# A change to a kernel

A Trainium2 kernel in Tile. Each change is traced through the code before it is run; then its result is given, and at the end why.

## The inputs

From the reference program:

~~~python
D_MODEL = 1024
BATCH = 1
SEQ = 1024
DEPTH = 2
DEC_BATCH = 8
DEC_SEQ = 8
PAST_LEN = 1024
PAGE_SIZE = 128
N_A_LAYERS = DEPTH // 2
N_B_LAYERS = DEPTH - N_A_LAYERS
EPS = 1e-6
A_HEADS = 8
A_DK = 128
A_DV = 128
CONV_W = 4
CHUNK = 64
A_QK_DIM = A_HEADS * A_DK
A_V_DIM = A_HEADS * A_DV
A_CONV_DIM = 2 * A_QK_DIM + A_V_DIM
A_PROJ_DIM = A_CONV_DIM + A_V_DIM + 2 * A_HEADS
B_GROUPS = ((128, 1), (512, 4), (2048, 16))
N_GROUPS = 3
B_HEADS = 16
B_DH = 64
B_KV_HEADS = 4
B_QPK = B_HEADS // B_KV_HEADS
B_BLOCK = 128
MAX_WINDOW = 2048
D_FF = -(-8 * D_MODEL // (3 * 256)) * 256
kernel_name = 'yoco_gated_deltanet_dilated_window_step'
_drawn_inputs = setup_inputs
def setup_inputs(seed: int = 0) -> dict:
    key = jax.random.key(seed)
    ks = jax.random.split(key, 20)
    f32 = jnp.float32
    win_buf = min(MAX_WINDOW, PAST_LEN)
    def nrm(k, shape, scale):
        return jax.random.normal(k, shape, f32) * scale
    dt = jnp.exp(jax.random.uniform(ks[11], (N_A_LAYERS, A_HEADS), f32, math.log(1e-3), math.log(1e-1)))
    return {
        'x_prompt': nrm(ks[0], (BATCH, SEQ, D_MODEL), 1.0),
        'x_sample': nrm(ks[1], (DEC_BATCH, DEC_SEQ, D_MODEL), 1.0),
        'state_conv': nrm(ks[2], (N_A_LAYERS, DEC_BATCH, CONV_W - 1, A_CONV_DIM), 1.0),
        'state_delta': nrm(ks[3], (N_A_LAYERS, DEC_BATCH, A_HEADS, A_DK, A_DV), 0.3),
        'cache_k': nrm(ks[4], (DEC_BATCH, win_buf, B_KV_HEADS, B_DH), 1.0),
        'cache_v': nrm(ks[5], (DEC_BATCH, win_buf, B_KV_HEADS, B_DH), 1.0),
        'norms': 1.0 + nrm(ks[6], (DEPTH, 4, D_MODEL), 0.05),
        'kv_norm': 1.0 + nrm(ks[7], (D_MODEL,), 0.05),
        'a_w_in': nrm(ks[8], (N_A_LAYERS, D_MODEL, A_PROJ_DIM), D_MODEL ** -0.5),
        'a_conv_w': nrm(ks[9], (N_A_LAYERS, CONV_W, A_CONV_DIM), CONV_W ** -0.5),
        'a_log': jnp.log(jax.random.uniform(ks[10], (N_A_LAYERS, A_HEADS), f32, 1.0, 16.0)),
        'a_dt_bias': dt + jnp.log(-jnp.expm1(-dt)),
        'a_o_gain': 1.0 + nrm(ks[12], (N_A_LAYERS, A_DV), 0.05),
        'a_w_out': nrm(ks[13], (N_A_LAYERS, A_V_DIM, D_MODEL), A_V_DIM ** -0.5),
        'b_w_kv': nrm(ks[14], (D_MODEL, 2 * B_KV_HEADS * B_DH), D_MODEL ** -0.5),
        'b_w_q': nrm(ks[15], (N_B_LAYERS, D_MODEL, N_GROUPS * B_HEADS * B_DH), D_MODEL ** -0.5),
        'b_w_o': nrm(ks[16], (N_B_LAYERS, B_HEADS * B_DH, D_MODEL), (B_HEADS * B_DH) ** -0.5),
        'ffn_w_in': nrm(ks[17], (DEPTH, D_MODEL, 2 * D_FF), D_MODEL ** -0.5),
        'ffn_w_out': nrm(ks[18], (DEPTH, D_FF, D_MODEL), D_FF ** -0.5),
    }
def setup_inputs(seed=0):
    import zlib
    import numpy as np
    out = dict(_drawn_inputs(seed))
    spreads = {}
    factors = {}
    for name, (base, spread) in spreads.items():
        noise = np.random.default_rng([zlib.crc32(name.encode()), seed]).standard_normal(out[name].shape)
        drawn = base * np.exp(spread * noise) if base else spread * noise
        out[name] = __import__('jax').numpy.asarray(drawn.astype(out[name].dtype))
    for name, factor in factors.items():
        out[name] = (out[name] * factor).astype(out[name].dtype)
    return out
~~~

## The kernel

This version passes the check below. Parts that the changes do not touch are left out, as marked.

~~~python
import math
import numpy as np
from contextlib import ExitStack, nullcontext
from functools import partial
from itertools import cycle, islice
import concourse.bass as bass
import concourse.tile as tile
from concourse import mybir
from concourse.masks import make_identity
from concourse._compat import with_exitstack
F32 = mybir.dt.float32
F32R = mybir.dt.float32r
# ... lines 13 to 16 left out
PSUM = bass.MemoryType.PSUM
DRAM = bass.MemoryType.DRAM
P = 128
D = 1024
KD = D // P
SP = 1024
DB, DL = 8, 8
SD = DB * DL
T = SP + SD
# ... lines 26 to 32 left out
HC = ((0, 288), (288, 256))
def tok(tt):
    return (tt * P, P) if tt < 8 else (SP, SD)
def merge(*threads):
    done = [[0.0, i, t] for i, t in enumerate(threads)]
# ... lines 38 to 60 left out
class Net:
# ... lines 62 to 66 left out
        self.ps = ctx.enter_context(tc.tile_pool(name="ps", bufs=1, space=PSUM))
# ... lines 68 to 73 left out
    def banks(self, **tags):
        i = 0
        self.tags = {}
        for t, n in tags.items():
            self.tags[t] = cycle(range(i, i + n))
            i += n
# ... lines 80 to 86 left out
    def bank(self, tag):
        return self.ps.tile([P, 512], F32, tag=f"b{next(self.tags[tag])}", name=tag)
    def load_gains(self, norms, kv_norm, raw, bank):
# ... lines 90 to 94 left out
        rows = (nn + 1) * KD
        nc.tensor.transpose(pt[:, :rows], raw[:rows, :P], self.ident[:rows, :rows])
        self.gain = self.const.tile([P, nn + 1, KD], F32, name="gain")
        nc.vector.tensor_copy(self.gain.rearrange("p n k -> p (n k)"), pt[:, :rows])
    def wtile(self, view, shape, gain=None, eng=None):
# ... lines 100 to 107 left out
        hi, lo = v(w[:, 0]), v(w[:, 1])
# ... lines 109 to 111 left out
        nc.scalar.activation(hi, v(raw), AF.Copy)
        self.nsplit += 1
        eng = nc.gpsimd if self.nsplit % 3 else nc.vector
        eng.tensor_sub(lo, v(raw), hi)
        return hi, lo
# ... lines 117 to 125 left out
    def h_tiles(self):
        return tuple(self.hpool.tile([P, KD, T], F32R, tag=n, name=n) for n in ("h_hi", "h_lo"))
    def scale(self, tt, x, grow, xn=None):
# ... lines 129 to 141 left out
    def flipped(self, x, hi, lo, bank):
        nc = self.nc
        p, n = x.shape[0], x.shape[1] // P
        for g in range(0, n, 4):
# ... lines 146 to 149 left out
            s = slice(g, g + 4)
            nc.scalar.activation(hi[:, s], v, AF.Copy)
            nc.vector.tensor_sub(lo[:, s], v, hi[:, s])
# ... lines 153 to 158 left out
        row = self.norms[l, i]
        self.nc.sync.dma_start(g, bass.AP(tensor=row.tensor, offset=row.offset, ap=[[0, P], [1, D]]))
        return g
    def residual(self, tt, y, xin, xout, grow, store=None):
# ... lines 163 to 169 left out
        a, b = slice(0, 768), slice(768, D)
        nc.scalar.activation(y[:, b], y[:, b], AF.Copy, scale=r)
# ... lines 172 to 187 left out
    def stow(self, tt, x, grow):
# ... lines 189 to 192 left out
        self.scale(tt, x, grow, xs[:, half * D:half * D + D])
    def mate(self, tt, bank, tmp):
# ... lines 195 to 203 left out
        for j, x in enumerate((b11, b21, t2, t3, t1, t4, b22)):
# ... lines 205 to 211 left out
    def ffn_in(self, w_in, gs, gd):
        nc, tc = self.nc, self.tc
        with ExitStack() as es:
            fa, fb = self.pool(es, "ffa"), self.pool(es, "ffb")
            def load(n):
                w = (fa, fb)[n % 2].tile([P, KD, 256], F32, name="w")
                c = n % 2 * FF + n // 2 * 256
                for j in (slice(0, 4), slice(4, 8)):
                    nc.sync.dma_start(w[:, j], w_in[j.start * P:j.stop * P, c:c + 256].rearrange("(k p) c -> p k c", p=P))
                return w
            def operands(w):
# ... lines 223 to 236 left out
                for j, x in enumerate((a11, a12, s2, s3, s1, a22, s4)):
# ... lines 238 to 240 left out
            def evac(i, c, x, k, ps, y):
                n0, n = HC[c]
# ... lines 243 to 245 left out
                def done(f, half, j):
                    out = y[:, f, half, n0:n0 + n]
# ... lines 248 to 266 left out
            for blk in range(NF // 2):
                y = self.wide().rearrange("p (f x t) -> p f x t", f=2, x=2)
                for k in range(2):
# ... lines 270 to 278 left out
                    for i, c in ((i, c) for c in range(2) for i in range(7)) if first else ((i, c) for i in range(7) for c in range(2)):
                        if first:
                            next(todo.pop(0))
                        ps, b = self.bank("mm"), self.fast[c][i]
                        seq = [(ws[i][:, u, q], b[v][:, q]) for q in range(4) for u, v in ((0, 0), (0, 1), (1, 0))]
                        for z, (u, v) in enumerate(seq):
# ... lines 285 to 298 left out
    def ffn_out(self, gs, gd, w_out, grow_idx, xin, xout, after, ends=False):
# ... lines 300 to 302 left out
        with ExitStack() as es:
# ... lines 304 to 321 left out
            L, R = slice(0, 512), slice(512, D)
# ... lines 323 to 326 left out
            wxs = [fe.tile([P, 2, 512], F32R, tag="wx", name="wx", bufs=2) for _ in range(2)]
            draw = {12: draws(12)}
            late = [fe.tile([P, D], F32, name=f"we{p}") for p in range(NP - 2, NP)]
            graw0 = [fo.tile([P, 512], F32, tag="graw", name="graw", bufs=GB) for _ in range(GB)]
            draw[0] = draws(0)
            we = [fe.tile([P, D], F32, name=f"we{p}") for p in range(NP - 2)] + late
            def load(j, p, tiles):
                g = graw0.pop(0) if graw0 else fo.tile([P, 512], F32, tag="graw", name="graw", bufs=GB)
                c = slice(tiles[0] * P, tiles[1] * P)
# ... lines 336 to 358 left out
            def step(j, p, tiles, g, w, x):
                for i in range(*tiles):
                    if p == 0:
                        acc[i] = self.bank("acc")
                    c = slice((i - tiles[0]) * P, (i - tiles[0] + 1) * P)
                    for n, (u, v) in enumerate(((0, 0), (1, 0), (0, 1))):
# ... lines 365 to 367 left out
                if j in (0, 1, 4):
# ... lines 369 to 371 left out
                    for n, (a, b) in enumerate(todo):
# ... lines 373 to 389 left out
            def steps(order):
                n, held = 0, None
                for i, x in enumerate(order):
# ... lines 393 to 398 left out
            def part(todo, n):
                for _ in islice(todo, n):
                    yield 1 / n
            todo = steps([(j, p, t) for j in range(7) for t in (((0, 2), (2, 3), (3, 4)) if ends and j == 6 else ((0, 4),)) for p in range(NP)])
            self.banks(acc=6, yd=1)
            for _ in part(todo, 5 * NP):
                pass
            se.close()
            self.banks(acc=6, sm=2)
# ... lines 408 to 414 left out
            def start(tt, _):
# ... lines 416 to 433 left out
            if ends:
                merge(part(todo, 2 * NP), rounds(5, 7))
                for _ in rounds(7, NT):
                    pass
            sw.close()
            if post:
                last, stage = list(TILES), post(es)
                for _ in rounds(5, NT + len(pre)):
# ... lines 442 to 444 left out
    def mixer_weights(self, es, w_out):
        nc = self.nc
        w = []
        for nh in range(2):
            mp = self.pool(es, "mixw")
            w.append([mp.tile([P, KD, 512], F32R, name=f"mw{nh}_{x}") for x in ("hi", "lo")])
        def split():
            with self.tc.tile_pool(name="mixr", bufs=4, side="right", reuse_waits="tile") as rp:
                for k in range(KD):
                    raw = rp.tile([P, D], F32, name="mw_raw")
                    nc.sync.dma_start(raw, w_out[k * P:(k + 1) * P, :])
                    for nh, (hi, lo) in enumerate(w):
                        r = raw[:, nh * 512:nh * 512 + 512]
                        nc.scalar.activation(hi[:, k], r, AF.Copy)
                        nc.vector.tensor_sub(lo[:, k], r, hi[:, k])
# ... lines 460 to 463 left out
    def mixer_out(self, mp, w, oT, grow_idx, xin, xout, after, late=False):
        nc = self.nc
        grow = self.gain_rows(*grow_idx, mp)
        def load(tt):
# ... lines 468 to 470 left out
            for k in (slice(0, KD - 1), slice(KD - 1, KD)) if late and tt == PAIRS[0] else (slice(0, KD),):
# ... lines 472 to 475 left out
        def product(tt, s, y, nh, ks=range(KD), ps=None):
            p = tok(tt)[1]
            c = slice(nh * 512, nh * 512 + 512)
            whi, wlo = w[nh]
            ps = ps or self.bank("mm")
            for k in ks:
                seq = ((s[:, k, :P], whi), (s[:, k, P:], whi), (s[:, k, :P], wlo)) if tt < 8 else ((s[:, k, :2 * p], whi), (s[:, k, :2 * p], wlo))
                for i, (a, b) in enumerate(seq):
# ... lines 484 to 495 left out
        for i, nh in [(i, nh) for i in range(NT - 2) for nh in range(2)] + [(i, nh) for nh in range(2) for i in (NT - 2, NT - 1)]:
# ... lines 497 to 506 left out
            if nh == 0 and i and i - 1 in y and i < NT - 1:
                settle(i - 1)
                m = after[1](PAIRS[i - 2]) if i > 1 else ()
                for _ in islice(m, 4):
                    pass
            else:
                for _ in m:
# ... lines 514 to 521 left out
XW = 3 + SP + DB * (3 + DL)
CW = XW - 3
class Gdn:
# ... lines 525 to 571 left out
    def gdn(self, first, w_in, conv_w, a_log, dt_bias, o_gain, state_conv, state_delta, conv_p, conv_s, delta_p, delta_s,
# ... lines 573 to 575 left out
        on = self.dram.tile([H, P, T], F32, name="on")
        with ExitStack() as es:
            self.h_pool(es, side="right")
            hh = self.h_tiles()
            self.banks(mm=2, A=2, B=2, C=2)
# ... lines 581 to 643 left out
    def gdn_proj(self, col, h, w_in):
        nc = self.nc
        hi, lo = h
# ... lines 647 to 649 left out
        for n0, n in CHUNKS:
            if n0 == 0 and i + 1 < len(self.cols):
                self.ahead = load(self.cols[i + 1])
            ps = self.bank("mm")
            i_ = 0
            for k in range(KD):
                for a, b in ((w[0], hi), (w[0], lo), (w[1], hi)):
                    nc.tensor.matmul(ps[:, :n], a[:, k, :], b[:, k, n0:n0 + n], start=i_ == 0, stop=i_ == 23)
# ... lines 658 to 660 left out
            yield n0, n, ps
    def gdn_gates(self, heads, dp, h, w_in, on, oT, last, room=()):
        nc = self.nc
        for hd in heads:
# ... lines 665 to 670 left out
            for x in self.gdn_proj((3 * H + hd) * P, h, w_in):
                if x:
                    n0, n, ps = x
                    nc.scalar.activation(f[:, n0:n0 + n], ps[:, :n], AF.Silu)
                    if hd != last["hd"]:
                        nc.gpsimd.tensor_tensor(f[:, n0:n0 + n], f[:, n0:n0 + n], o[:, n0:n0 + n], op=ALU.mult)
# ... lines 677 to 679 left out
    def gdn_dense(self, hd, dp, h, w_in, cv, hist, last, qkv):
        nc = self.nc
        for x in range(3):
            tl = x * H + hd
            xr = dp.tile([P, XW], F32, name="xr")
            xd = xr[:, 3 + SP:XW].rearrange("p (b j) -> p b j", j=3 + DL)
            nc.gpsimd.memset(xr[:, 0:3], 0.0)
            nc.vector.tensor_copy(xd[:, :, 0:3], hist[:, tl].rearrange("p (b j) -> p b j", j=3))
            for y in self.gdn_proj(tl * P, h, w_in):
                if y:
                    n0, n, ps = y
                    a1 = min(n0 + n, SP)
                    nc.scalar.activation(xr[:, 3 + n0:3 + a1], ps[:, :a1 - n0], AF.Copy)
                    if n0 + n > SP:
                        nc.scalar.activation(xd[:, :, 3:], ps[:, a1 - n0:n].rearrange("p (b l) -> p b l", l=DL), AF.Copy)
                yield 1 / 72
            nc.gpsimd.tensor_copy(last[:, tl, 0:3], xr[:, SP:SP + 3])
# ... lines 697 to 699 left out
            nc.scalar.activation(yc, xr[:, 0:CW], AF.Copy, scale=w(0))
# ... lines 701 to 703 left out
            nc.scalar.activation(f[:, :SP], yc[:, :SP], AF.Silu)
            yd = bass.AP(tensor=yc.tensor, offset=yc.offset + SP + 3, ap=[list(yc.ap[0]), [3 + DL, DB], [1, DL]])
            nc.scalar.activation(f[:, SP:T].rearrange("p (b l) -> p b l", l=DL), yd, AF.Silu)
            nc.sync.dma_start(qkv[hd, x], f)
    def gdn_conv_rows(self, dp, last, conv_p, conv_s):
        nc = self.nc
        for i in range(6):
# ... lines 711 to 715 left out
            c = slice(i * 512, i * 512 + 512)
# ... lines 717 to 719 left out
    def gdn_stats(self, cp, dp, m, h, w_in, a_log, dt_bias, slot):
        nc = self.nc
        hi, lo = h
# ... lines 723 to 732 left out
        for n0, n in CHUNKS:
            ps = self.bank("mm")
            i = 0
            for k in range(KD):
                for b in (hi, lo):
                    nc.tensor.matmul(ps[:, :n], wv[:, k, :], b[:, k, n0:n0 + n], start=i == 0, stop=i == 15)
                    i += 1
            nc.scalar.activation(bd[:16, n0:n0 + n], ps[:16, :n], AF.Copy)
            nc.vector.tensor_add(bd[:16, n0:n0 + n], bd[:16, n0:n0 + n], ps[64:80, :n])
# ... lines 742 to 756 left out
        for s, rows in ((slice(0, 8), P), (slice(8, 9), SD)):
            nc.vector.tensor_copy(braw[:rows, s], pv[:rows, s, 0])
            nc.vector.tensor_tensor(x[:rows, s], pv[:rows, s, 1], ab[:rows, 1][:, None, :].to_broadcast([rows, s.stop - s.start, H]), op=ALU.add)
# ... lines 760 to 762 left out
        nc.scalar.activation(t, t, AF.Exp, scale=-1.0)
# ... lines 764 to 787 left out
        rows = self.rpool.tile([P, D], F32, tag="raw", name="gcrows", bufs=self.rb)[:72, :P]
        nc.vector.tensor_copy(rows, pg[:72, :P])
        c["gcd"] = self.dram.tile([72, P], F32, name="gcd")
        nc.sync.dma_start(c["gcd"], rows)
# ... lines 792 to 800 left out
    def gdn_prep(self, v, wk, slot, m, st, qkv):
        nc = self.nc
        ident, hd = self.ident, v["hd"]
        def small(name, bufs=2):
            return wk.tile([P, NT], F32, tag=name, name=name, bufs=bufs)
        bc = lambda col, s, rows=P, n=P: col[:rows, s][:, :, None].to_broadcast([rows, s.stop - s.start, n])
        rowsof = lambda c0: P if c0 < 8 else SD
        half = self.mhalf[:, :NT]
        def tpose(src):
            for c0, c1 in GR:
                ps = self.bank("A")
                for c in range(c0, c1):
                    t0, p = tok(c)
                    nc.tensor.transpose(ps[:p, (c - c0) * P:(c - c0 + 1) * P], src[:, t0:t0 + p], ident)
                n = rowsof(c0)
                yield slice(c0, c1), n, ps[:n, :(c1 - c0) * P].rearrange("p (c d) -> p c d", d=P)
# ... lines 817 to 832 left out
        for s, n, ps in tpose(kT):
# ... lines 834 to 836 left out
        for c0, c1 in GR:
            n = rowsof(c0)
            for e in range(c0, c1):
                nc.vector.scalar_tensor_tensor(aT[:n, e, :n], aT[:n, e, :n], st["gc"][:n, e, hd:hd + 1], m["low" if n == P else "low8"],
                                               op0=ALU.subtract, op1=ALU.min)
# ... lines 842 to 851 left out
        N0 = wk.tile([P, NT, 32], F32, tag="n0", name="n0")
        nc.gpsimd.memset(Nc[64:, 8], 0.0)
        nc.vector.tensor_copy(Dc, m["I16"][:, None, :].to_broadcast([P, NT, 16]))
        for c0, c1 in GR:
            s, n, k = slice(c0, c1), rowsof(c0), c1 - c0
            for a in range(0, k, 2):
# ... lines 858 to 864 left out
                d = slice(c0 + a, c0 + a + j)
# ... lines 866 to 870 left out
        for r in range(0, P, 32):
            q = slice(r, r + 32)
# ... lines 873 to 875 left out
        for s, n in ((slice(0, 8), P), (slice(8, 9), SD)):
            nc.vector.tensor_add(Nc[:n, s], N0[:n, s, :16], N0[:n, s, 16:])
        yield 0.02
        for s, n, ps in tpose(qT):
# ... lines 880 to 894 left out
            row = wk.tile([P, NT, 16], F32, tag="row", name="row", bufs=2)
# ... lines 896 to 901 left out
        for _ in vals:
            pass
        Dx = slot("Dx", bufs=2)
        for s, n in ((slice(0, 8), P), (slice(8, 9), SD)):
# ... lines 906 to 922 left out
        def products(lhsT, rhs, evac):
            for c0 in (0, 4):
# ... lines 925 to 927 left out
                evac(slice(c0, c0 + 4), ps[:, :, 0])
# ... lines 929 to 939 left out
        yield from products(Dx, Y, lambda c, ps: nc.scalar.activation(X[:, c], ps, AF.Copy, scale=-1.0))
# ... lines 941 to 948 left out
        ps = self.bank("B").rearrange("p (c j) -> p c j", j=64)
# ... lines 950 to 953 left out
        ps = self.bank("B").rearrange("p (c j) -> p c j", j=64)
        for c in range(8):
            nc.tensor.matmul(ps[:64, c], N[64:, c, :64], Dx[64:, c, 64:], start=True, stop=True)
        nc.scalar.activation(Dx[:64, :8, 64:], ps[:64], AF.Copy, scale=-1.0)
        v.update(kdec=kdec, vs=vs, aT=aT, bcol=bcol, rq=rq, T2=Dx)
    def gdn_scan(self, v, wk, slot, m, st, og, qkv, delta_p, delta_s, on, oT):
# ... lines 960 to 963 left out
        bc = lambda col, s, rows=P, n=P: col[:rows, s][:, :, None].to_broadcast([rows, s.stop - s.start, n])
        parts = ((slice(0, 8), P), (slice(8, 9), SD))
        def rtile(name, bufs=2):
# ... lines 967 to 975 left out
        S = None
        def decode():
            sd, kq = [], []
            for g in range(2):
# ... lines 980 to 984 left out
                for x, f in ((0, kT), (1, qT)):
                    nc.gpsimd.tensor_tensor(kqm[:, :, x], f[:, None, SP:T].to_broadcast([P, 4, SD]), q8, op=ALU.mult)
# ... lines 987 to 995 left out
            nc.scalar.activation(t[SD:], p1[SD:, :P], AF.Copy, scale=gam[SD:, 8, hd:hd + 1])
# ... lines 997 to 1000 left out
            nc.scalar.activation(u[:SD], p2[:SD, :P], AF.Copy, scale=bcol[:SD, 8:9])
# ... lines 1002 to 1007 left out
            for g in range(2):
                b4 = slice(4 * g, 4 * g + 4)
# ... lines 1010 to 1015 left out
            for g in range(2):
                b4 = slice(4 * g, 4 * g + 4)
# ... lines 1018 to 1024 left out
        for c in range(8):
# ... lines 1026 to 1038 left out
            nc.scalar.activation(u, p2[:, :P], AF.Copy, scale=bcol[:, c:c + 1])
# ... lines 1040 to 1042 left out
            So, S = S, rtile("S")
# ... lines 1044 to 1049 left out
            if c:
                nc.tensor.matmul(p4[:, P:2 * P], qT[:, t0:t0 + P], So, start=True, stop=True)
                t = rtile("t1")
                nc.scalar.activation(t, p4[:, P:2 * P], AF.Copy, scale=gam[:, c, hd:hd + 1])
# ... lines 1054 to 1058 left out
        for _ in dec:
# ... lines 1060 to 1077 left out
        for c0, c1 in GR:
# ... lines 1079 to 1087 left out
            else:
                nc.scalar.activation(ot[:, t0:t0 + n], ps[:, :n], AF.Copy, scale=og)
            yield 0.02
        if "gate" in v:
            nc.scalar.dma_start(oT[hd], ot[:, :T])
        else:
            nc.sync.dma_start(on[hd], ot[:, :T])
G = 3
NKV, QPK, DH = 4, 4, 64
DIL = (1, 4, 16)
WIN = (128, 512, 2048)
SLOPE = [[2.0 ** (-8.0 * (g * 16 + h + 1) / 48) for h in range(16)] for g in range(G)]
SLOPE = [[float(np.float32(x)) for x in r] for r in SLOPE]
FAR = 1e30
DCOL = 1176
def decode_bias():
    a = np.arange(256)
    g2a = 256 * (a // 128) + 16 * ((a % 128) // 8) + a % 8
    b = np.arange(264)
    cols = ((1, 512 + np.arange(256)), (2, g2a), (1, 768 + np.arange(264)), (0, 896 + np.arange(136)),
            (2, 512 + 16 * (b // 8) + b % 8))
    out = np.empty((P, DCOL), np.float32)
    r = np.arange(P)
    head, l = 4 * (r // 32) + r % 4, (r % 32) // 4
    n = 0
    for g, t in cols:
        dist = (1024 + l)[:, None] - t[None, :]
        ok = (dist >= 0) & (dist <= WIN[g]) & (dist % DIL[g] == 0)
        s = np.asarray(SLOPE[g], np.float32)[head]
        out[:, n:n + len(t)] = np.where(ok, -s[:, None] * dist.astype(np.float32), np.float32(-FAR))
        n += len(t)
    return out
class Attn:
    def kv_weights(self, w_kv):
        nc = self.nc
        ws = []
        for k in range(0, KD, 2):
            raw = self.rpool.tile([P, 2, 512], F32, tag="raw", name="raw", bufs=self.rb)
            nc.sync.dma_start(raw, w_kv[k * P:(k + 2) * P, :].rearrange("(k p) c -> p k c", p=P))
            w = self.wpool.tile([P, 2, 2, 512], F32R, tag="w", name="w", bufs=self.wb)
            for x in range(2):
                g = self.gain[:, 8, k + x:k + x + 1]
                nc.scalar.activation(w[:, 0, x], raw[:, x], AF.Copy, scale=g)
                nc.vector.scalar_tensor_tensor(w[:, 1, x], raw[:, x], g, w[:, 0, x], op0=ALU.mult, op1=ALU.subtract)
            ws.append((w[:, 0], w[:, 1]))
        return ws
    def kv_proj(self, tt, h, w, kv, outs):
        nc = self.nc
        kc, vc, ks, vs = outs
        hi, lo = h[:2]
        t0, p = tok(tt)
        c = slice(t0, t0 + p)
        ps = self.bank("mm")
        i = 0
        for k in range(KD):
            whi, wlo = (x[:, k % 2] for x in w[k // 2])
            for a, b in ((hi, whi), (lo, whi), (hi, wlo)):
                nc.tensor.matmul(ps[:p], a[:, k, c], b, start=i == 0, stop=i == 23)
                i += 1
        o = self.rpool.tile([P, D], F32, tag="raw", name="kv_o", bufs=self.rb)[:, :768].rearrange("p (k x d) -> p x k d", k=NKV, x=3)
        for x in range(3):
            c = x // 2 * 256
            nc.scalar.activation(o[:p, x], ps[:p, c:c + 256].rearrange("p (k d) -> p k d", d=DH), AF.Copy)
        nc.sync.dma_start(kv[t0:t0 + p].rearrange("p k x d -> p (k x d)"), o.rearrange("p x k d -> p k x d")[:p])
        kd, vd = (kc[t0:t0 + p], vc[t0:t0 + p]) if tt < 8 else (ks, vs)
        for x, dst in ((0, kd), (2, vd)):
            nc.sync.dma_start(dst.rearrange("p (k d) -> p k d", d=DH), o[:p, x])
    def attn_prompt(self, ap, bp, h, w_q, kv, qd, st, oT):
        nc = self.nc
        dist = bp.tile([P, G, 256], F32, name="dist", bufs=1)
        for g, d in ((0, 1), (1, 4)):
            nc.gpsimd.iota(dist[:, g], pattern=[[d, 256]], base=-d * P, channel_multiplier=-d, allow_small_or_imprecise_dtypes=True)
            nc.gpsimd.affine_select(out=dist[:, g], in_=dist[:, g], pattern=[[-1, 256]], base=P, channel_multiplier=1,
                                    compare_op=ALU.is_ge, fill=-FAR)
            nc.gpsimd.affine_select(out=dist[:, g], in_=dist[:, g], pattern=[[1, 256]], base=0, channel_multiplier=-1,
                                    compare_op=ALU.is_ge, fill=-FAR)
        d2 = dist[:, 2, :P]
        nc.gpsimd.iota(d2, pattern=[[16, P]], base=0, channel_multiplier=-16, allow_small_or_imprecise_dtypes=True)
        nc.gpsimd.affine_select(out=d2, in_=d2, pattern=[[-1, P]], base=0, channel_multiplier=1, compare_op=ALU.is_ge, fill=-FAR)
        nc.gpsimd.affine_select(out=d2.rearrange("p (c i) -> p c i", c=2), in_=d2.rearrange("p (c i) -> p c i", c=2),
                                pattern=[[64, 2], [0, 64]], base=63, channel_multiplier=-1, compare_op=ALU.is_ge, fill=-FAR)
# ... lines 1169 to 1174 stand in the diff
            if i < n:
                ts.append(self.q_proj(units[i], bp, v, h, w_q, qd))
            if i == 2:
                self.spread_rows(ap, *v["spread"])
            if 0 < i <= n:
                ts.append(self.attend(units[i - 1], push, bp, v, kv, dist, i == n))
            if i > 1 and i % 6 == 1:
                last = self.combine(units[i - 2][0], ap, v, oT, st)
                ts += [last] if i < n else []
            merge(*ts)
        return last
# ... lines 1186 to 1212 stand in the diff
                at = ((g * NKV + kv_) * 2 + pr) * SD
                nc.sync.dma_start(qd[:, at:at + SD], t)
        v[u] = qs
    def load_kv(self, kv_, g, bp, kv):
        nc = self.nc
        d = DIL[g]
        t = bp.tile([P, 8, 3, DH], F32, name="kvt", bufs=1)
        w = 3 * DH
        def src(first, *dims):
            return bass.AP(tensor=kv.tensor, offset=kv.offset + kv_ * w + first * NKV * w, ap=[[n * NKV * w, s] for n, s in dims] + [[1, w]])
        if g == 0:
            parts = [(t, src(0, (1, P), (P, 8)))]
        elif g == 1:
            parts = [(t[:, c::2], src(4 * P * c, (4, P), (1, 4))) for c in range(2)]
        else:
            parts = [(t[64 * c:64 * c + 64], src(c, (16, 64), (2, 8))) for c in range(2)]
        for dst, x in parts:
            nc.sync.dma_start(dst.rearrange("p j x d -> p j (x d)"), x)
        vh = bp.tile([P, 8, 2, DH], F32R, name="vh")
        nc.scalar.activation(vh[:, :, 0], t[:, :, 2], AF.Copy)
        nc.vector.tensor_sub(vh[:, :, 1], t[:, :, 2], vh[:, :, 0])
        kh = bp.tile([P, SP], F32R, name="kh")
        kl = bp.tile([P, SP], F32R, name="kl")
        for b in range(2):
            ps = self.bank("tr")
            for j in range(4):
                nc.tensor.transpose(ps[:, j * P:(j + 1) * P], t[:, 4 * b + j, 0:2].rearrange("p x d -> p (x d)"), self.ident)
            s = slice(b * 512, b * 512 + 512)
            nc.scalar.activation(kh[:, s], ps, AF.Copy)
            nc.vector.tensor_sub(kl[:, s], ps, kh[:, s])
        return kh, kl, vh
    def attend(self, u, push, bp, v, kv, dist, last):
        nc = self.nc
        kv_, g, pr = u
        if not v.get("kv"):
            v["kv"] = self.load_kv(kv_, g, bp, kv)
        if pr == 0:
            v["now"] = v["kv"]
        stat = bp.tile([P, 2, 2, 8], F32, name="stat")
        x = (u, v.pop(u), v["now"], dist, stat)
        for b in range(8):
            if pr and b == 3 and not last:
                v["kv"] = self.load_kv(kv_ + g // 2, (g + 1) % G, bp, kv)
            for _ in push((x, b)):
                yield 1 / 30
        if last:
            for i in range(4):
                for _ in push(None):
                    pass
    @staticmethod
    def span(g, b):
        first = b == 0 if g == 0 else b % 2 == 0 if g == 1 else True
        return (b, 1) if first else (b - 1, 2)
    def scores(self, i, _, ap, bp, v, st):
        nc = self.nc
        ((kv_, g, pr), qs, (kh, kl, vh), dist, stat), b = i
        kb, nk = self.span(g, b)
        n = nk * P
# ... lines 1271 to 1278 stand in the diff
            nc.vector.tensor_tensor_reduce(out=s[:, a, :n], in0=ps[:, a, :n], in1=dist[:, g, bo:bo + n], scale=-SLOPE[g][kv_ * 4 + pr * 2 + a],
                                           scalar=FAR, op0=ALU.add, op1=ALU.min, accum_out=m)
            nc.scalar.activation(s[:, a, :n], s[:, a, :n], AF.Exp, bias=m, scale=-1.0, accum_out=stat[:, 1, a, b:b + 1])
        return s
    def rest(self, i, p, ap, bp, v, st):
        return p
    def flip(self, i, p, ap, bp, v, st):
        nc = self.nc
        ((kv_, g, pr), qs, kvs, dist, stat), b = i
        nk = self.span(g, b)[1]
        pt = self.bank("tr").rearrange("p (j a q) -> p j a q", j=2, a=2)
        for j in range(nk):
            for a in range(2):
                nc.tensor.transpose(pt[:, j, a], p[:, a, j * P:(j + 1) * P], self.ident)
        ph = bp.tile([P, 2, 2, P], F32R, name="ph", bufs=3)
        pl = bp.tile([P, 2, 2, P], F32R, name="pl", bufs=3)
        nc.scalar.activation(ph[:, :nk], pt[:, :nk], AF.Copy)
        nc.vector.tensor_sub(pl[:, :nk], pt[:, :nk], ph[:, :nk])
        return ph, pl
    def outputs(self, i, parts, ap, bp, v, st):
        nc = self.nc
        ((kv_, g, pr), qs, (kh, kl, vh), dist, stat), b = i
        k0, nk = self.span(g, b)
        if b == 0:
            v["o", kv_, pr, g] = ap.tile([P, SP], F32, tag="og", name="og", bufs=7)
        if b % 2 == 0:
            v["po"] = self.bank("o").rearrange("p (b a q) -> p b a q", b=2, a=2)
        o, po = v["o", kv_, pr, g], v["po"]
        ph, pl = parts
        seq = [(vh[:, k0 + j, u], x[:, j]) for j in range(nk) for u, x in ((0, ph), (0, pl), (1, ph))]
        for j, (w, x) in enumerate(seq):
            nc.tensor.matmul(po[:64, b % 2], w, x, start=j == 0, stop=j == len(seq) - 1)
        if b % 2:
            for a in range(2):
                rows = o[64 * a:64 * a + 64]
                if g == 0:
                    dst = rows[:, (b - 1) * P:(b + 1) * P].rearrange("p (b q) -> p b q", b=2)
                elif g == 1:
                    dst = rows.rearrange("p (b q r) -> p r b q", b=2, r=4)[:, b // 2]
                else:
                    dst = rows.rearrange("p (q r) -> p r q", r=16)[:, 2 * (b - 1):2 * (b + 1)]
                x = po[:64, :, a]
                if g == 2:
                    x = x.rearrange("p b (c q) -> p b c q", c=2)
                    dst = dst.rearrange("p (b c) q -> p b c q", b=2)
                if a:
                    nc.vector.tensor_copy(dst, x)
                else:
                    nc.scalar.activation(dst, x, AF.Copy)
        if b == 7:
            pst = self.bank("tr")
            nc.tensor.transpose(pst[:32, :P], stat.rearrange("p x a b -> p (x a b)"), self.ident)
            row = bp.tile([32, P], F32, name="srow")
            nc.vector.tensor_copy(row, pst[:32, :P])
            for x in range(2):
                nc.sync.dma_start(st[kv_, g, 2 * pr:2 * pr + 2, x].rearrange("a (b q) -> a b q", q=P), row[16 * x:16 * x + 16])
    def spread_rows(self, ap, heads, blk, ws):
        nc = self.nc
        for t in (heads.bitcast(F32), blk, ws.bitcast(F32)):
            nc.vector.memset(t, 0.0)
        two = ap.tile([64, 4], F32, name="ctwo", bufs=1)
        nc.vector.tensor_reduce(two, self.ident[:64, :64].rearrange("p (x a c) -> p a x c", x=2, c=8), axis=AX.XY, op=ALU.add)
        nc.vector.tensor_copy(heads[:64], two[:, :, None].to_broadcast([64, 4, DH]))
        nc.vector.tensor_reduce(blk[:64], self.ident[:64, :64].rearrange("p (x c) -> p c x", c=8), axis=AX.X, op=ALU.add)
    def combine(self, kv_, ap, v, oT, st):
        nc = self.nc
        R = 32
        yield 0.7 if kv_ < NKV - 1 else 0.01
        t = ap.tile([R, G, 2, P], F32, name="mst", tag="mst", bufs=2)
        for g, d in enumerate(DIL):
            n = P // d
            for a in range(4):
                src = st[kv_, g, a]
                nc.sync.dma_start(t[8 * a:8 * a + 8, g].rearrange("p x (r i) -> p (x r) i", r=d),
                                  bass.AP(tensor=src.tensor, offset=src.offset, ap=[[n, 8], [SP // d, 2 * d], [1, n]]))
        yield 0.05
        def nat(x, g):
            return t[:, g, x].rearrange("p (r i) -> p i r", r=DIL[g])
        def tmp(name):
            return ap.tile([R, P], F32, name=name, tag=name, bufs=1)
        M = tmp("cm")
        v3 = lambda y, g: y.rearrange("p (i r) -> p i r", r=DIL[g])
        nc.vector.tensor_tensor(v3(M, 1), v3(t[:, 0, 0], 1), nat(0, 1), op=ALU.min)
        nc.vector.tensor_tensor(v3(M, 2), v3(M, 2), nat(0, 2), op=ALU.min)
        w = ap.tile([R, G, P], F32, name="cw", bufs=1)
        for g in range(G):
            nc.vector.tensor_tensor(v3(w[:, g], g), v3(M, g), nat(0, g), op=ALU.subtract)
# ... lines 1366 to 1374 left out
        for g in range(G):
# ... lines 1376 to 1381 left out
        for g in range(G):
            o = [v.pop(("o", kv_, pr, g)) for pr in range(2)]
            for h in range(2):
                c = slice(512 * h, 512 * h + 512)
# ... lines 1386 to 1388 left out
                for pr in range(2):
                    f = self.bank("tr")
                    nc.tensor.matmul(f, heads[:, 2 * pr:2 * pr + 2].rearrange("p a d -> p (a d)"), r.rearrange("p c i -> p (c i)"), start=True, stop=True)
                    nc.vector.tensor_tensor(o[pr][:, c], o[pr][:, c], f, op=ALU.mult)
                    yield 0.0125
                    if g:
                        eng = nc.vector if pr and kv_ == NKV - 1 else nc.gpsimd
                        eng.tensor_add(acc[pr][:, c], acc[pr][:, c], o[pr][:, c])
                        yield 0.0125
            acc = acc if g else o
        for pr in range(2):
            (nc.sync if kv_ < NKV - 1 else nc.gpsimd).dma_start(oT[kv_ * 2 + pr, :, :SP], acc[pr])
    def attn_decode(self, es, kv, qd, cache_k, cache_v, dbias, oT):
        nc, tc = self.nc, self.tc
        ip, dp = (es.enter_context(tc.tile_pool(name=n, bufs=2, side="right", reuse_waits="tile")) for n in ("deci", "dec"))
        def load(src, x, nm, n, b):
            t = ip.tile([P, 7, 256], F32, name=nm, bufs=n)
            o = src.offset + b * 1024 * 256
            for i in range(2):
                nc.sync.dma_start(t[:, i], bass.AP(tensor=src.tensor, offset=o + i * 256 * 256, ap=[[16 * 256, 16], [256, 8], [1, 256]]))
            nc.sync.dma_start(t[:, 2:6], bass.AP(tensor=src.tensor, offset=o + 512 * 256, ap=[[256, P], [256 * P, 4], [1, 256]]))
            nc.sync.dma_start(t[:DL, 6].rearrange("p (k d) -> p k d", d=DH), kv[SP + b * DL:SP + (b + 1) * DL, :, x])
# ... lines 1411 to 1414 left out
        qb = ip.tile([P, G, 2, DB, 2, DL, 4], F32, name="qb", bufs=1)
        nc.gpsimd.memset(qb.rearrange("p g j b k l q -> p (g j b k l q)"), 0.0)
        qt = ip.tile([P, G, NKV, 2, SD], F32, name="qt", bufs=1)
        nc.sync.dma_start(qt.rearrange("p g k r t -> p (g k r t)"), qd)
        for k in range(NKV):
            for p in range(4):
                a = p % 2
                k2 = k % 2
                for g in range(G):
# ... lines 1424 to 1431 left out
        def keys(b, _):
# ... lines 1433 to 1440 left out
        def values(b, pt):
# ... lines 1442 to 1444 left out
            if b % 4 == 3:
                for kv_ in range(NKV):
                    for a in range(2):
                        k = kv_ % 2
                        src = po[-1][64 * k:64 * k + 64, :, kv_ // 2, 32 * k:32 * k + 32].rearrange("p b (l h a) -> p a h b l", l=DL, a=2)[:, a]
                        for h in range(2):
                            nc.vector.tensor_copy(oo[64 * a:64 * a + 64, 2 * kv_ + h, b - 3:b + 1], src[:, h])
        yield
        push = stream(keys, lambda b, kt: self.dec_probs(b, dp, kt, qb, bias), lambda b, s: s, flips, values)
        for b in (*range(DB), None, None, None, None):
            for _ in push(b):
                pass
            yield 1 / 12
        nc.sync.dma_start(oT[:, :, SP:T].rearrange("k p t -> p k t"), oo.rearrange("p k b l -> p k (b l)"))
    def dec_keys(self, dp, kc):
# ... lines 1460 to 1462 left out
        for j in range(2):
            for i0, i1 in ((0, 4), (4, 7)):
                ps = self.bank("tr")
# ... lines 1466 to 1474 left out
    def dec_probs(self, b, dp, kt, qb, bias):
        nc = self.nc
        b1, b2, b3 = self.bank("s1"), self.bank("s2"), self.bank("s3")
        st = dp.tile([P, 4], F32, name="dst")
# ... lines 1479 to 1488 left out
        for i, (ps, c0, n) in enumerate(((b1, 0, 512), (b2, 512, 400), (b3, 912, 264))):
            nc.vector.tensor_tensor_reduce(out=s[:, c0:c0 + n], in0=ps[:, :n], in1=bias[:, c0:c0 + n], scale=-1.0, scalar=FAR,
# ... lines 1491 to 1493 left out
        nc.scalar.activation(s, s, AF.Exp, bias=m[:, 0:1], scale=-1.0, accum_out=m[:, 1:2])
# ... lines 1495 to 1501 left out
    def dec_flips(self, dp, s):
        nc = self.nc
        pt = dp.tile([P, 7, P], F32, name="dpt")
        src = (256, 384, 0, 128, 512, 640, 768)
        for i0, i1 in ((0, 4), (4, 7)):
            ps = self.bank("tr")
            for i in range(i0, i1):
                p = P if i < 6 else DL
                nc.tensor.transpose(ps[:p, (i - i0) * P:(i - i0 + 1) * P], s[:, src[i]:src[i] + p], self.ident)
# ... lines 1511 to 1521 left out
class Trunk(Net, Gdn, Attn):
    def run(self, a, dbias, outs):
        nc, tc = self.nc, self.tc
        yp, ys, conv_p, delta_p, kcp, vcp, conv_s, delta_s, kcs, vcs = outs
        self.norms = a["norms"]
        def dram(name, shape):
            return self.dram.tile(shape, F32, name=name)
        def rows(p, s):
            return lambda tt: p[tt * P:(tt + 1) * P, :] if tt < 8 else s
        def scratch(name):
            t = dram(name, [T, D])
            return rows(t[:SP], t[SP:T])
        x0 = rows(a["x_prompt"][0], a["x_sample"].rearrange("b l d -> (b l) d"))
        x1, x2, x3 = (scratch(n) for n in ("x1", "x2", "x3"))
        x4 = rows(yp[0], ys.rearrange("b l d -> (b l) d"))
        oT = dram("oT", [KD, P, T])
        def first(h, room, banks):
            grow = room()[:, :D]
            def load(tt, _):
                x = room()[:tok(tt)[1], :D]
                nc.sync.dma_start(x, x0(tt))
                if tt == 0:
                    self.gain_rows(0, 0, None, g=grow)
                return self.scale(tt, x, grow, room()[:, :D])
            staged(range(NT), load, lambda tt, xn: self.turn(tt, xn, h, banks[tt % len(banks)]))
            self.load_gains(a["norms"], a["kv_norm"], room(), banks[0])
        em, mw = ExitStack(), []
        def tail():
            w, split = self.mixer_weights(em, a["a_w_out"][0])
            mw.extend(w)
            return split
        self.gdn(first, a["a_w_in"][0], a["a_conv_w"][0], a["a_log"][0], a["a_dt_bias"][0], a["a_o_gain"][0],
                 a["state_conv"][0], a["state_delta"][0], conv_p[0, 0], conv_s[0], delta_p[0, 0], delta_s[0], oT, tail)
        def into(gain, box):
            def scale(tt, x):
                if not box:
                    box.extend(self.h_tiles())
                    box.append(gain and self.gain_rows(*gain, self.rpool, "pre"))
                return self.scale(tt, x, box[2])
            return scale, lambda tt, xn: self.turn(tt, xn, box[:2], "sm")
        def fast(gain):
            box = []
            def stow(tt, x):
                if not box:
                    box.append(self.gain_rows(*gain, self.rpool, "pre"))
                self.stow(tt, x, box[0])
            def mate(tt):
                if tt in (4, 5, 8):
                    return self.mate(tt, "sm", lambda: self.rpool.tile([P, D], F32, tag="raw", name="sums", bufs=self.rb))
                return ()
            return stow, mate
        gs, gd = dram("gs", [NF // 2, P, 7, 512]), dram("gd", [NF, P, SD])
        with ExitStack() as eh:
            h2 = []
            with ExitStack() as ef:
                self.fast = []
                self.fast_pool(ef)
                with em as es:
                    mixer = self.mixer_out(self.mixer_pool(es), mw, oT, (0, 1), x0, x1, fast((0, 2)), late=True)
                    next(mixer)
                    self.weights(es, 3, 1)
                    self.banks(mm=4, sm=4)
                    merge(mixer)
                with ExitStack() as es:
                    self.fast_pool(ef)
                    self.banks(mm=6, sm=2)
                    self.ffn_in(a["ffn_w_in"][0], gs, gd)
            kv = dram("kv", [T, NKV, 3, DH])
            qd = dram("qd", [P, G * NKV * 2 * SD])
            flat = lambda t: t.rearrange("b t k d -> (b t) (k d)")
            kv_outs = [flat(t) for t in (kcp, vcp, kcs, vcs)]
            def after():
                self.h_pool(eh, side="right")
                def proj(es):
                    self.wpool, self.wb = self.pool(es, "ffkv"), 4
                    self.banks(mm=6, sm=2)
                    w = self.kv_weights(a["b_w_kv"])
                    return lambda tt: self.kv_proj(tt, h2, w, kv, kv_outs)
                return into(None, h2), proj
            self.ffn_out(gs, gd, a["ffn_w_out"][0], (0, 3), x1, x2, after)
            ea, ed = ExitStack(), ExitStack()
            ap = ea.enter_context(tc.tile_pool(name="att", bufs=2, reuse_waits="tile"))
            with ExitStack() as es:
                self.weights(es, 2, 2)
                bp = es.enter_context(tc.tile_pool(name="unit", bufs=2, reuse_waits="tile"))
                self.banks(mm=2, sc=2, tr=2, o=2)
                rest = self.attn_prompt(ap, bp, h2, a["b_w_q"][0], kv, qd, dram("st", [NKV, G, 4, 2, SP]), oT)
        with ea:
            decode = self.attn_decode(ed, kv, qd, a["cache_k"], a["cache_v"], dbias, oT)
            next(decode)
            self.banks(tr=3, s1=1, s2=1, s3=1, o=2)
            merge(rest, islice(decode, 3))
        self.fast = []
        with ExitStack() as ef:
            with ExitStack() as es:
                mp = self.mixer_pool(es)
                w, split = self.mixer_weights(es, a["b_w_o"][0])
                with ed:
                    mixer = self.mixer_out(mp, w, oT, (1, 1), x2, x3, fast((1, 2)))
                    def ahead():
                        yield 0.6
                        next(mixer)
                    merge(decode, split, ahead())
                self.fast_pool(ef)
                self.weights(es, 3, 1)
                self.banks(mm=4, sm=4)
                merge(mixer)
            with ExitStack() as es:
                self.fast_pool(ef)
                self.banks(mm=6, sm=2)
                self.ffn_in(a["ffn_w_in"][1], gs, gd)
        self.ffn_out(gs, gd, a["ffn_w_out"][1], (1, 3), x3, x4, lambda: ((), None), ends=True)
@with_exitstack
def tile_yoco_step(ctx, tc, *aps):
    args = dict(zip(_INS, aps))
    dbias, outs = aps[len(_INS)], aps[len(_INS) + 1:]
    ctx.enter_context(tc.nc.allow_non_contiguous_dma(reason="strided rows of weights, states and caches"))
    Trunk(ctx, tc).run(args, dbias, outs)
_INS = ['x_prompt', 'x_sample', 'state_conv', 'state_delta', 'cache_k', 'cache_v', 'norms', 'kv_norm', 'a_w_in', 'a_conv_w',
        'a_log', 'a_dt_bias', 'a_o_gain', 'a_w_out', 'b_w_kv', 'b_w_q', 'b_w_o', 'ffn_w_in', 'ffn_w_out']
_OUTS = [(1, 1024, 1024), (8, 8, 1024), (1, 1, 3, 3072), (1, 1, 8, 128, 128), (1, 1024, 4, 64), (1, 1024, 4, 64),
         (1, 8, 3, 3072), (1, 8, 8, 128, 128), (8, 8, 4, 64), (8, 8, 4, 64)]
def kernel(**inputs):
    import concourse.bacc as _bacc
    import concourse.tile as _tile
    from concourse.bass_utils import run_bass_kernel_spmd as _run
    nc = _bacc.Bacc("TRN2", target_bir_lowering=False, num_devices=1)
    arrays, args = {}, []
    for name in _INS + ["decode_bias"]:
        x = np.ascontiguousarray(inputs[name]) if name in inputs else decode_bias()
        arrays[f"in_{name}_dram"] = x
        args.append(nc.dram_tensor(f"in_{name}_dram", x.shape, mybir.dt.from_np(x.dtype), kind="ExternalInput").ap())
    for i, shape in enumerate(_OUTS):
        args.append(nc.dram_tensor(f"out_{i}_dram", shape, F32, kind="ExternalOutput").ap())
    with _tile.TileContext(nc) as tc:
        tile_yoco_step(tc, *args)
    r = _run(nc, [arrays], core_ids=[0])
    return tuple(r.results[0][f"out_{i}_dram"] for i in range(len(_OUTS)))
~~~

## The check

Each version is built for the chip and then run in the instruction-level simulator with its race detector on. The run must end, and the outputs must be finite and agree with the reference within bounds. A version can fail by a data race, a semaphore race, a deadlock, NaN or inf, wrong values, a read of memory that it has not written, or a refusal by the build. The simulator fills memory that was never written with NaN and refuses most reads of bytes that still belong to an earlier tile. Tile gives a tile its slot at its first write; tiles of one tag take their slots in the order in which the code first writes them, while other ready work may be reordered; a deadlock over slots is found when the kernel is built. The race detector takes semaphore waits and drains, with what follows from them, as order. Queue order serves between TensorE's matmuls and transposes, except in the row-tile case below; on another engine it does not order a compute instruction's write after an earlier compute instruction's read, whatever the distance. It also counts as data races, when nothing orders them, two engines on one PSUM bank and 32-partition quadrant, reads included; two matmuls from different row tiles of one tiling mode into one bank and quadrant; and two Pool instructions in which different Q7 cores both read or both write the same 16 partitions, the cores being counted from each operand's start partition. A wait on an engine's compute instruction covers its earlier compute instructions. Most reads of SBUF or PSUM bytes last written under another tensor's name are refused, padding included.

## Change 1, to the kernel above

~~~diff
--- before.py
+++ after.py
@@ -1169,6 +1169,10 @@
         units = [(kv_, g, pr) for kv_ in range(NKV) for g in range(G) for pr in range(2)]
         v = {"spread": (ap.tile([P, 4, DH], F32R, name="cheads", bufs=1), ap.tile([P, 8], F32, name="cblk", bufs=1), ap.tile([P, G, P], F32R, name="cws", bufs=1))}
         n = len(units)
+        v["over"] = bp.tile([P, n], F32, name="over", bufs=1)
+        for i, (kv_, g, pr) in enumerate(units):
+            for a in range(2):
+                nc.gpsimd.memset(v["over"][64 * a:64 * a + 64, i:i + 1], 0.125 / SLOPE[g][kv_ * 4 + pr * 2 + a])
         push = stream(*(partial(f, ap=ap, bp=bp, v=v, st=st) for f in (self.scores, self.rest, self.flip, self.rest, self.outputs)))
         for i in range(n + 2):
             ts = []
@@ -1186,27 +1190,25 @@
     def q_proj(self, u, bp, v, h, w_q, qd):
         nc = self.nc
         kv_, g, pr = u
-        hi, lo = h[:2]
+        h_hi, h_lo = h[:2]
         col = g * 1024 + (kv_ * 4 + pr * 2) * DH
         w = self.wtile(w_q[:, col:col + P].rearrange("(k p) c -> p k c", p=P), [P, KD, P], gain=self.gain[:, 4], eng=nc.gpsimd)
         d = DIL[g]
-        qs = [bp.tile([P, SP], F32R, tag=f"qs{a}", name="qs") for a in range(2)]
+        qs = bp.tile([P, 2, SP], F32R, name="qs")
+        c = v["over"][:, ((kv_ * G + g) * 2 + pr):][:, :1]
         for n0, n in CHUNKS:
             ps = self.bank("mm")
             i = 0
             for k in range(KD):
-                for a, b in ((w[0], hi), (w[0], lo), (w[1], hi)):
+                for a, b in ((w[0], h_hi), (w[0], h_lo), (w[1], h_hi)):
                     nc.tensor.matmul(ps[:, :n], a[:, k, :], b[:, k, n0:n0 + n], start=i == 0, stop=i == 23)
                     i += 1
                 yield 1 / 24
             a1 = min(n0 + n, SP) - n0
-            for a in range(2):
-                src = ps[64 * a:64 * a + 64, :a1].rearrange("p (i r) -> p i r", r=d)
-                def dst(rows):
-                    return qs[a][rows].rearrange("p (r i) -> p i r", r=d)[:, n0 // d:(n0 + a1) // d, :]
-                c = 0.125 / SLOPE[g][kv_ * 4 + pr * 2 + a]
-                nc.scalar.activation(dst(slice(0, 64)), src, AF.Copy, scale=c)
-                nc.vector.scalar_tensor_tensor(dst(slice(64, 128)), src, c, dst(slice(0, 64)), op0=ALU.mult, op1=ALU.subtract)
+            src = ps[:, :a1].rearrange("p (i r) -> p i r", r=d)
+            hi, lo = (qs[:, x].rearrange("p (r i) -> p i r", r=d)[:, n0 // d:(n0 + a1) // d, :] for x in range(2))
+            nc.scalar.activation(hi, src, AF.Copy, scale=c)
+            nc.vector.scalar_tensor_tensor(lo, src, c, hi, op0=ALU.mult, op1=ALU.subtract)
             if n0 + n > SP:
                 t = bp.tile([P, SD], F32, name="qdt")
                 nc.scalar.activation(t, ps[:, a1:n], AF.Copy, scale=0.125)
@@ -1271,8 +1273,9 @@
         bo = P if (nk == 1 and g < 2) else 0
         ps = self.bank("sc").rearrange("p (a k) -> p a k", a=2)
         for a in range(2):
-            for j, k in enumerate((kh, kl)):
-                nc.tensor.matmul(ps[:, a, :n], qs[a][:, b * P:(b + 1) * P], k[:, kb * P:kb * P + n], start=j == 0, stop=j == 1)
+            rows = slice(64 * a, 64 * a + 64)
+            for j, (x, k) in enumerate(((0, kh), (1, kh), (0, kl))):
+                nc.tensor.matmul(ps[:, a, :n], qs[rows, x, b * P:(b + 1) * P], k[rows, kb * P:kb * P + n], start=j == 0, stop=j == 2)
         s = bp.tile([P, 2, 256], F32, name="s", bufs=4)
         for a in range(2):
             m = stat[:, 0, a, b:b + 1]
~~~

### Trace

1. The hunks, in order.
- Hunk 1 (`attn_prompt`): adds tile `over`, [128, 24] F32, pool `bp`, bufs=1. Adds 48 GpSimd memsets, each on 64 partitions and one column.
- Hunk 2a (`q_proj`): renames `hi, lo` to `h_hi, h_lo`. Tags `qs0`, `qs1` ([128, 1024] each) become one tag `qs`, [128, 2, 1024] F32R. The scale `c` becomes a [128, 1] column of `over`.
- Hunk 2b (`q_proj`): the PSUM evacuation of bank tag `mm` goes from two ScalarE plus two VectorE instructions on 64 partitions to one of each on 128 partitions.
- Hunk 3 (`scores`): per head `a`, two matmuls with 128 contraction rows become three with 64 rows, `rows = slice(64 * a, 64 * a + 64)`. The output stays `ps[:, a, :n]` of bank tag `sc`.

2. The memsets. `n = len(units)` = 4·3·2 = 24. Trip i=0, unit (0,0,0): a=0 writes `over[0:64, 0]`, a=1 writes `over[64:128, 0]`. Trip i=13, unit (2,0,1): heads 2·4+2+a = 10, 11. Trip i=23, unit (3,2,1): heads 14, 15, inside the 16 slopes. All 128 × 24 elements are written under the name `over` before `q_proj` is traced, so no unwritten read arises. GpSimd writes SBUF here, which is legal, and the start partitions are 0 and 64.

3. Do the memsets race on the Q7 cores? The check counts cores from each operand's start partition. The a=0 memset has cores 0 to 3 on partitions 0 to 63. The a=1 memset has cores 0 to 3 on partitions 64 to 127. Across trips, a given 16 partitions of `over` are always written by the same core, since each half keeps its start. The neighbours on the engine, the `iota` and `affine_select` on `dist`, start at partition 0, so partitions 64 to 79 belong to core 4 there and to core 0 in an a=1 memset. The tiles and bytes differ. The check counts this partition overlap when nothing orders the two; whether anything orders them cannot be settled from the printed lines, so it stays an open possibility, not a finding.

4. The index of `c`. `units` runs kv_, then g, then pr, so unit (kv_, g, pr) sits at (kv_·3+g)·2+pr. That is the expression in `v["over"][:, ((kv_ * G + g) * 2 + pr):][:, :1]`. Unit (0,0,1) gives 1, (2,0,1) gives 13, (3,2,1) gives 23. Partitions 0 to 63 of `ps` hold head a=0 and 64 to 127 head a=1, as the old `ps[64 * a:64 * a + 64]` shows, and `over` follows the same split. The scale is right.

5. The evacuation operands. `nc.scalar.activation(hi, src, AF.Copy, scale=c)` reads PSUM, takes an F32 [128, 1] scale from SBUF and writes SBUF. `nc.vector.scalar_tensor_tensor(lo, src, c, hi, ...)` has one tensor input in PSUM, one in SBUF, and a pointer scalar. The SBUF inputs `c` and `hi` both start at partition 0, and so does the output. Both engines read one bank, but the VectorE instruction reads `hi`, so it waits on the ScalarE instruction that writes it. The later `qdt` copy reads the same bank on ScalarE, and Tile serializes two engines on one bank within a tensor. This place closes.

6. Coverage and slots of `qs`. `CHUNKS` is left out. The slices `n0 // d:(n0 + a1) // d` are unchanged, and each chunk now fills all 128 partitions of both `qs[:, 0]` and `qs[:, 1]`, the same columns as before. Space per partition was 2 tags × 2 bufs × 4096 B = 16384 B and is now 2 × 8192 B = 16384 B, plus 96 B before padding for `over`. At trip i, `q_proj(units[i])` and `attend(units[i - 1])` hold two tiles; the slot depth was 2 per tag and is still 2, with the same lifetimes, so no new slot wait appears.

7. Values of the scores. `o` is written with `c = x // 2 * 256`, so x=0 and x=1 both hold K. The transpose of `t[:, 4 * b + j, 0:2]` therefore puts K on rows 0 to 63 and again on rows 64 to 127 of `kh` and `kl`. For a=1, `qs[64:128, x]` meets `k[64:128]`, the second copy. The sum is hi·kh + lo·kh + hi·kl; only lo·kl is dropped, as in `((w[0], h_hi), (w[0], h_lo), (w[1], h_hi))`. Both operands start on the same partition. `start=j == 0` for a=1 clears the bank's bits after group a=0 is complete, and leaves its data. The arithmetic holds.

8. Placement in PSUM. `self.bank("sc")` is one [128, 512] F32 tile, 2 KiB per partition, one bank. `banks(mm=2, sc=2, tr=2, o=2)` gives `sc` tags b2 and b3. The view `"p (a k) -> p a k", a=2` puts a=0 at columns 0 to 255 and a=1 at columns 256 to 511 of that bank. Both outputs span 128 partitions, as the stationary operand has 128 columns, so all four quadrants are written by each head.

9. The matmuls by hand. First trip, unit (0,0,0), b=0: `span` gives (0, 1), n=128. Matmuls 1 to 3 use `qs[0:64, x, 0:128]` and `k[0:64, 0:128]` and write columns 0 to 127. Matmuls 4 to 6 use `qs[64:128, x, 0:128]` and `k[64:128, 0:128]` and write columns 256 to 383 of the same bank. For b=1, n=256: columns 0 to 255 and 256 to 511 of the other bank. Last trip, unit (3,2,1), b=7: n=128, the same pattern. The Trainium skill, TensorE: Matmul & The Clock Gate, states that the row of the tile position follows the operands' start partition and that matmuls in distinct row groups run concurrently. So a=0 is the row tile at 0 and a=1 the row tile at 64, both 64 rows by 128 columns, one tiling mode.

10. Is anything placed between matmul 3 and matmul 4? The loop `for a in range(2)` issues the six back to back. The readers, `tensor_tensor_reduce(... in0=ps[:, a, :n] ...)`, come in a later loop, so no wait on another engine falls between the groups. The two groups write disjoint columns and share no data. Tile gives two TensorE instructions queue order only, and the check does not accept queue order across row tiles. The Trainium skill, PSUM — Partial Sum Buffer, states that different row tiles may not use one bank at once, that software has to synchronize them, and that such writes into one bank and quadrant raised the collision error. Before the change both heads used 128 rows from partition 0, a single row tile, where queue order served. The new pair is unordered on every call of `scores`.

11. Weighing. Steps 2 and 4 to 7 show no refusal, unwritten read, slot deadlock or wrong value. The Pool question of step 3 is only possible, and would be a data race as well. The conflict of step 10 does not depend on the schedule: it is met at the first `scores` call, unit (0,0,0), b=0, when the row tile at 64 writes the bank and quadrants that the row tile at 0 has just written. The forecast is a data race, a PSUM bank conflict between row tiles.

Verdict before the run: it fails with a data race (chance of passing: 4 in 100).

### Result

The version failed with a data race.

~~~text
PsumBankConflict: PSUM bank conflict (core 0): PE WRITE(sc_17445) and the earlier PE WRITE(sc_17445) both use PSUM bank 0, partitions 0-31, and nothing orders them: the earlier instruction is PE instruction #9350 and engine PE is only synchronized with PE instructions through #9337. PSUM collision: two Tensor Engine matmuls from different row tiles (stationary operands at SBUF partitions 0 and 64, tiling mode 64x128) write the same PSUM bank quadrant (partitions 0-127 and 0-127) without ordering. The PE array runs different row tiles of one tiling mode concurrently; on trn2 this is NRT error 1004 (PSUM_COLLISION) at 4 or more fp32 columns per matmul and silently wrong sums at 1-2 columns.
Prior Instruction I-17448 :  PE Matmult wait:S[DVE_49]>=1995 out=[dt.float32@sc_17445_set:[[512, 128], [1, 128]]] in=[dt.float32r@kl_17429_set:[[1024, 64], [1, 128]], dt.float32r@qs_17327_set:[[2048, 64], [1, 128]]] start_tensor_calc=False stop_tensor_calc=True tile_size=(64, 128) tile_position=(0, 0) 
Current Instruction I-17449 :  PE Matmult out=[dt.float32@sc_17445_set+256:[[512, 128], [1, 128]]] in=[dt.float32r@kh_17428_set+65536:[[1024, 64], [1, 128]], dt.float32r@qs_17327_set+131072:[[2048, 64], [1, 128]]] start_tensor_calc=True stop_tensor_calc=False tile_size=(64, 128) tile_position=(64, 0) 
~~~

## Trying a fix

Step 10 found this fault. I-17448, the last matmul of a=0 at tile_position (0, 0), and I-17449, the first of a=1 at (64, 0), write sc_17445 in bank 0. PE is synchronized only through #9337, not #9350. Each head needs its own bank.

~~~diff
--- before.py
+++ after.py
@@ -1272,13 +1272,13 @@
         n = nk * P
         bo = P if (nk == 1 and g < 2) else 0
-        ps = self.bank("sc").rearrange("p (a k) -> p a k", a=2)
+        ps = [self.bank("sc") for _ in range(2)]
         for a in range(2):
             rows = slice(64 * a, 64 * a + 64)
             for j, (x, k) in enumerate(((0, kh), (1, kh), (0, kl))):
-                nc.tensor.matmul(ps[:, a, :n], qs[rows, x, b * P:(b + 1) * P], k[rows, kb * P:kb * P + n], start=j == 0, stop=j == 2)
+                nc.tensor.matmul(ps[a][:, :n], qs[rows, x, b * P:(b + 1) * P], k[rows, kb * P:kb * P + n], start=j == 0, stop=j == 2)
         s = bp.tile([P, 2, 256], F32, name="s", bufs=4)
         for a in range(2):
             m = stat[:, 0, a, b:b + 1]
-            nc.vector.tensor_tensor_reduce(out=s[:, a, :n], in0=ps[:, a, :n], in1=dist[:, g, bo:bo + n], scale=-SLOPE[g][kv_ * 4 + pr * 2 + a],
+            nc.vector.tensor_tensor_reduce(out=s[:, a, :n], in0=ps[a][:, :n], in1=dist[:, g, bo:bo + n], scale=-SLOPE[g][kv_ * 4 + pr * 2 + a],
                                            scalar=FAR, op0=ALU.add, op1=ALU.min, accum_out=m)
             nc.scalar.activation(s[:, a, :n], s[:, a, :n], AF.Exp, bias=m, scale=-1.0, accum_out=stat[:, 1, a, b:b + 1])
~~~

Each `scores` call draws both `sc` banks, so a=0 always takes one and a=1 the other, and the bank total stays 8. Reuse waits for the VectorE read, which follows the matmuls. No double buffer remains, but each read is issued in the same call, so no slot deadlock appears. The Pool memsets ran before the first `scores` call without a report. A second, hidden fault is the remaining risk, and it is small. Chance of passing: 90 in 100.

The patched version passed the check.

The run confirms the patch under the simulator's checks; it was not run on a chip. The patch cures the fault: each head keeps its own `sc` bank, and the row-sliced matmuls stay. It gives up the double buffer of `sc`, so a head's next scores wait for the VectorE read of its last ones. "Each head needs its own bank" is too strong: an explicit wait between the heads would also serve. No other place needs mending.

## Why change 1 failed

The rule that decides the case stands in the check's text and in the Trainium skill, PSUM — Partial Sum Buffer: different row tiles of one tiling mode may not write one bank and quadrant at once, and software must order them. The shared bank also stood in the passing kernel, protected by 128-row operands from partition 0, one row tile, where queue order serves.

A chip would be harmed: the skill page reports error 1004 at 4 or more fp32 columns per matmul, and these write 128 or 256. No chip run is shown.

The trace in hindsight. The forecast was right. Steps 8 to 10 decided it, and they hold. Step 8's tags b2 and b3 follow from the printed `banks`; the message's bank 0 names a PSUM bank, not a tag, so the step stands. Step 3's doubt on the Pool memsets did not become a fault in the check: the patched version keeps them and passes. The run does not show what orders them. Step 6 rested on the left-out `CHUNKS`.

To carry over. When a change narrows matmul operands to partition slices with different starts, such as 0 and 64, check whether their outputs share a PSUM bank and quadrant. In one tiling mode, disjoint columns and TensorE queue order do not protect them; separate banks or an explicit wait do.
